# A change to a kernel

A Trainium2 kernel in raw Bass. Each change is traced through the code before it is run; then its result is given, and at the end why.

## The inputs

From the reference program:

~~~python
D_MODEL = 1024
BATCH = 1
SEQ = 256
DEPTH = 1
EPS = 1e-6
NEG_INF = -1e30
FORCE_BONUS = 1e4
NSA_HEADS = 8
NSA_KV_GROUPS = 2
NSA_HPG = NSA_HEADS // NSA_KV_GROUPS
NSA_HEAD_DIM = 64
CMP_BLOCK = 32
CMP_STRIDE = 16
CMP_HIDDEN = 128
SEL_BLOCK = 64
SEL_TOPK = 16
N_LOCAL_FORCED = 2
WINDOW = 512
SEL_Q_CHUNK = 64
Q_BLOCK = 128
MLA_HEADS = 8
MLA_Q_LORA = 256
MLA_KV_LORA = 128
MLA_NOPE_DIM = 64
MLA_ROPE_DIM = 32
MLA_V_DIM = 64
ROPE_THETA = 10000.0
PEER_HEADS = 8
PEER_N_KEYS = 128
PEER_N_EXPERTS = PEER_N_KEYS * PEER_N_KEYS
PEER_QUERY_DIM = 256
PEER_TOPK = 16
PEER_TOKEN_CHUNK = 256
NSA_Q_W = NSA_HEADS * NSA_HEAD_DIM
NSA_KV_W = NSA_KV_GROUPS * NSA_HEAD_DIM
NSA_GATE_W = 3 * NSA_HEADS
MLA_OUT_W = MLA_HEADS * MLA_V_DIM
IN_SPLITS = (NSA_Q_W, NSA_KV_W, NSA_KV_W, NSA_KV_W, NSA_KV_W, NSA_KV_W, NSA_KV_W, NSA_GATE_W,
             MLA_Q_LORA, MLA_KV_LORA, MLA_ROPE_DIM, D_MODEL, D_MODEL)
IN_WIDTH = sum(IN_SPLITS)
~~~

The reference program's inputs, by name, type and shape:

~~~text
x: float32 [1, 256, 1024]
positions: int32 [1, 256]
norm1_g: float32 [1, 1024]
w_in: float32 [1, 1024, 3768]
nsa_cmp_pos_k: float32 [1, 32, 64]
nsa_cmp_w1_k: float32 [1, 2048, 128]
nsa_cmp_w2_k: float32 [1, 128, 64]
nsa_cmp_pos_v: float32 [1, 32, 64]
nsa_cmp_w1_v: float32 [1, 2048, 128]
nsa_cmp_w2_v: float32 [1, 128, 64]
mla_q_norm_g: float32 [1, 256]
mla_kv_norm_g: float32 [1, 128]
mla_w_uq: float32 [1, 256, 768]
mla_w_ukv: float32 [1, 128, 1024]
w_branch_nsa: float32 [1, 512, 1024]
w_branch_mla: float32 [1, 512, 1024]
w_out: float32 [1, 1024, 1024]
norm2_g: float32 [1, 1024]
peer_w_query: float32 [1, 1024, 2048]
peer_sub_keys_1: float32 [1, 128, 128]
peer_sub_keys_2: float32 [1, 128, 128]
peer_expert_down: float32 [1, 16384, 1024]
peer_expert_up: float32 [1, 16384, 1024]
norm_f_g: float32 [1024]
~~~

## The kernel

This version passes the check below. Parts that the changes do not touch are left out, as marked.

~~~python
from contextlib import ExitStack
import numpy as np
import concourse.bass as bass
from concourse import mybir
F32 = mybir.dt.float32
U32 = mybir.dt.uint32
I32 = mybir.dt.int32
ALU = mybir.AluOpType
ACT = mybir.ActivationFunctionType
AXX = mybir.AxisListType.X
P = 128
DM = 1024
TOK = 256
NT = TOK // P
KC = DM // P
HD = 64
NH = 8
# ... lines 18 to 21 left out
TOP = 16
EPS = 1e-6
NEG = -1e30
LOWEST = -3e38
GELU_C = 0.044715
GELU_S = float(np.sqrt(2.0 / np.pi))
RING = 8
SLOTS = TOP
STEPS = 2 * NH
LAST = STEPS - 1
DIAGS = SLOTS
LAG = 5
PICKS = 4
ADDED = (1, 3, 5, 7, 9, 11)
# ... lines 36 to 46 stand in the diff
    def link(self, ins):
        ins.then_inc(self.sem, 1)
        self.n += 1
        self.eng.wait_ge(self.sem, self.turn + self.n)
# ... lines 51 to 57 left out
def up_place(n):
    if n < TAIL:
        return False, n % RING, n // RING + 1
    i = n - TAIL
    turn, i = i // (2 * RING), i % (2 * RING)
    if i % 2:
        return True, i // 2, STEPS * SLOTS // RING + 1 + turn
    slot = (TAIL + i // 2) % RING
    return False, slot, (TAIL + i // 2) // RING + 1 + turn
def block_program(nc, a, out):
    ctx = ExitStack()
    with ctx:
        def sb(name, words, dt=F32):
            return ctx.enter_context(nc.sbuf_tensor(name, [P, words], dt))
        def sem(name):
            return ctx.enter_context(nc.semaphore(name))
        region_q = sb("region_q", 16384)
        region_w = sb("region_w", 16384)
# ... lines 76 to 88 left out
        banks = [ctx.enter_context(nc.psum_tensor(f"bank{i}", [P, 512], F32)) for i in range(4)]
# ... lines 90 to 92 left out
        def view(t, at, *dims):
            n = int(np.prod(dims))
            v = t[:, at:at + n]
            if len(dims) == 2:
                return v.rearrange("p (a b) -> p a b", a=dims[0])
            if len(dims) == 3:
                return v.rearrange("p (a b c) -> p a b c", a=dims[0], b=dims[1])
            return v
        xs = view(x_sb, 0, 2, 1024)
        gt = view(gates, 0, 2, 2048)
        xTv = view(xT, 0, 8, 256)
        gfb = view(xT, 0, 1024)
        oTv = view(oT, 0, 8, 256)
        win = [view(region_q, 4096 * b, 4096) for b in range(2)]
        def chunk(c):
            return win[c % 2][:, 0:8 * CHUNKS[c][1]].rearrange("p (k n) -> p k n", k=KC)
        at = [8192]
        def in_q(*dims):
            v = view(region_q, at[0], *dims)
            at[0] += int(np.prod(dims))
# ... lines 113 to 115 left out
        S_sb = [in_q(2, 256) for _ in range(2)]
        P_sb = [in_q(2, 256) for _ in range(2)]
        PT_sb = [in_q(512) for _ in range(2)]
        o_nsa = [in_q(512) for _ in range(2)]
        o_tmp = in_q(512)
# ... lines 121 to 127 stand in the diff
        at[0] = 4096
        def in_w(*dims):
            v = view(region_w, at[0], *dims)
            at[0] += int(np.prod(dims))
# ... lines 132 to 136 left out
        w1 = [in_w(16, P) for _ in range(2)]
        kvc = [in_w(256) for _ in range(2)]
        kk = [[in_w(256) for _ in range(2)] for _ in range(2)]
        blk = [in_w(16, 32) for _ in range(2)]
        mla_tok = in_w(2, MLA_W)
        ropt = [in_w(12, 16) for _ in range(2)]
        trig = in_w(2, 2, 16)
        ang = in_w(5, 32)
        pos_row = in_w(2, 16)
# ... lines 146 to 153 stand in the diff
            at[0] += int(np.prod(dims))
            return v
        qT = in_b(4, 256)
        keyT = [in_b(256) for _ in range(2)]
        val = [in_b(2, P) for _ in range(2)]
# ... lines 159 to 173 left out
        at[0] = 0
# ... lines 175 to 185 left out
        soft = [in_b(TOP) for _ in range(2)]
        hdn = in_b(TOP)
        gel = in_b(3, TOP)
        cof = [in_b(TOP) for _ in range(2)]
        diag = in_b(DIAGS, P)
        d_stat = in_b(16)
        assert at[0] <= 6400
# ... lines 193 to 197 left out
        x_in = [sem(f"x_in{t}") for t in range(2)]
        win_in = [sem(f"win_in{b}") for b in range(2)]
        win_q_in = sem("win_q_in")
# ... lines 201 to 207 stand in the diff
        rstd1, rstd_mla, rstd2, rstd3 = (sem(n) for n in ("rstd1", "rstd_mla", "rstd2", "rstd3"))
        ssq = [sem(f"ssq_x{t}") for t in range(2)]
        xn_ready = sem("xn_ready")
        xt_mm, xt_cp = sem("xt_mm"), sem("xt_cp")
        a_mm, a_cp = sem("a_mm"), sem("a_cp")
# ... lines 213 to 226 left out
        ot_mm, ot_cp = sem("ot_mm"), sem("ot_cp")
        y_mm, y_used, merged = sem("y_mm"), sem("y_used"), sem("merged")
        mg_mm, mg_cp, wo_mm, h_ready = sem("mg_mm"), sem("mg_cp"), sem("wo_mm"), sem("h_ready")
# ... lines 230 to 233 left out
        dn_in = [sem(f"dn_in{r}") for r in range(RING)]
        up_in = [sem(f"up_in{r}") for r in range(RING)]
# ... lines 236 to 242 left out
        UNITS = [(kind, t, j) for kind in ("sel", "win", "mla") for t in range(2) for j in range(4)]
        def heads(kind, j):
            return (2 * j, 2 * j + 1) if kind == "mla" else (j, 4 + j)
        def rope_quad(h):
# ... lines 247 to 258 stand in the diff
            return ((4, 5), (0, 1))[t][half]
        def xt2_bank(t, half):
            return ((4, 5), (2, 3))[t][half]
# ... lines 262 to 268 stand in the diff
            return 2 * tile_of(s) + half
        w_in = a["w_in"]
        tok_rows = [slice(t * P, (t + 1) * P) for t in range(2)]
        def normed(t, half):
            return gt[:, t, DM + half * 512:DM + (half + 1) * 512]
# ... lines 274 to 280 stand in the diff
        block = ctx.enter_context(nc.Block())
        @block.sync
        def _(sp):
            def load_chunk(c):
                c0, n = CHUNKS[c]
                if c >= 2:
                    sp.wait_ge(a_mm, CHUNK_UNITS[c - 2])
                if c != 3:
                    sp.dma_start(chunk(c), w_in[:, c0:c0 + n].rearrange("(k p) n -> p k n", p=P)).then_inc(win_in[c % 2], 16)
                    return
                pairs = chunk(c).rearrange("p k (j g c) -> p k j g c", j=4, g=2)
                for g in range(2):
                    for k in range(KC):
                        sp.dma_start(pairs[:, k, :, g, :], w_in[k * P:(k + 1) * P, 256 * g:256 * (g + 1)].rearrange(
                            "p (j c) -> p j c", j=4)).then_inc(win_q_in, 16)
            for t in range(2):
                sp.dma_start(xs[:, t, :], a["x"][tok_rows[t], :]).then_inc(x_in[t], 16)
            load_chunk(0)
            load_chunk(1)
            uq = a["w_uq"].rearrange("(k p) (h c) -> p k h c", p=P, h=NH)
            ukv = a["w_ukv"].rearrange("p (h c) -> p h c", h=NH)
            for k in range(2):
                sp.dma_start(w_uqn[:, k, :].rearrange("p (h c) -> p h c", h=NH), uq[:, k, :, 0:HD]).then_inc(mla_w_in, 16)
                sp.dma_start(w_uqp[:, k, :].rearrange("p (h c) -> p h c", h=NH), uq[:, k, :, HD:QKW]).then_inc(mla_w_in, 16)
            sp.dma_start(w_uk.rearrange("p (h c) -> p h c", h=NH), ukv[:, :, 0:HD]).then_inc(mla_w_in, 16)
            sp.dma_start(w_uv.rearrange("p (h c) -> p h c", h=NH), ukv[:, :, HD:2 * HD]).then_inc(mla_w_in, 16)
            for v, name in enumerate(("w1k", "w1v")):
                sp.dma_start(w1[v], a[name].rearrange("(l p) n -> p l n", p=P)).then_inc(cmp_w_in, 16)
            for c in range(2):
                sp.dma_start(w2kd[:, c * HD:(c + 1) * HD], a["w2k"]).then_inc(cmp_w_in, 16)
            sp.dma_start(w2v, a["w2v"]).then_inc(cmp_w_in, 16)
            load_chunk(2)
            for v in range(2):
                sp.wait_ge(a_cp, 3 + v)
                for g in range(2):
                    rows = slice(g * HD, (g + 1) * HD)
# ... lines 317 to 336 stand in the diff
                sp.wait_ge((out_ready, out_act)[half], (2, 1)[half])
                sp.dma_start(out[tok_rows[1], cols[half]], gt[:, 0, cols[half]]).then_inc(out_sem, 16)
            sp.wait_ge(out_sem, 48)
        @block.gpsimd
        def _(pool):
# ... lines 342 to 347 left out
            def rstd(dst, src, n):
                own.link(pool.tensor_scalar(out=dst, in0=src, scalar1=1.0 / n, scalar2=EPS, op0=ALU.mult, op1=ALU.add))
# ... lines 350 to 375 left out
            for t in range(2):
                for part, width in enumerate((256, 128)):
                    pool.wait_ge(ssq_mla, 2 * t + part + 1)
                    rstd(stat[:, 8 + 2 * t + part:9 + 2 * t + part], stat[:, 4 + 2 * t + part:5 + 2 * t + part], width).then_inc(rstd_mla, 1)
# ... lines 380 to 397 left out
            def rstd_h(t):
                pool.wait_ge(ssq2, 2 * t + 2)
                own.link(pool.tensor_tensor(out=stat[:, 16 + t:17 + t], in0=stat[:, 32 + 2 * t:33 + 2 * t],
                                            in1=stat[:, 33 + 2 * t:34 + 2 * t], op=ALU.add))
                rstd(stat[:, 18 + t:19 + t], stat[:, 16 + t:17 + t], DM).then_inc(rstd2, 1)
            rstd_h(0)
            def gather(row, arrived, table, k, s):
                pool.indirect_dma_start(
                    out=row, out_offset=None, in_=table,
                    in_offset=bass.IndirectOffsetOnAxis(ap=chosen[s % PICKS][:, k:k + 1], axis=0)).then_inc(arrived, 16)
            def down(n):
                s, k = n // SLOTS, n % SLOTS
                if k == 0:
# ... lines 411 to 417 stand in the diff
                if n >= TAIL + 2 * RING:
                    pool.wait_ge(up_used, n - 2 * RING + 1)
                elif low:
                    pool.wait_ge(dn_used, (STEPS - 1) * SLOTS + RING + slot + 1)
                elif n >= TAIL:
                    pool.wait_ge(up_used, TAIL - RING + (n - TAIL) // 2 + 1)
# ... lines 424 to 443 stand in the diff
                    pool.wait_ge(ssq3, 1)
                    rstd(stat[:, 26:27], stat[:, 24:25], DM).then_inc(rstd3, 1)
                up(n)
                if n + SLOTS + LAG < STEPS * SLOTS:
                    down(n + SLOTS + LAG)
            pool.wait_ge(ssq3, 2)
            own.link(pool.tensor_scalar(out=stat[:, 25:26], in0=stat[:, 29:30], scalar1=DM * EPS, scalar2=None, op0=ALU.add))
            pool.wait_ge(ssq3, 3)
            own.link(pool.tensor_scalar(out=stat[:, 27:28], in0=stat[:, 28:29], scalar1=stat[:, 25:26], scalar2=1.0 / DM,
                                        op0=ALU.add, op1=ALU.mult))
            pool.tensor_tensor(out=stat[:, 27:28], in0=stat[:, 27:28], in1=stat[:, 63:64], op=ALU.pow).then_inc(rstd3, 1)
        @block.scalar
        def _(act):
            own = Steps(act, own_act)
            def copy(out_, in_, scale=1.0):
                return act.activation(out_, in_, ACT.Copy, scale=scale)
            act.wait_ge(x_in[1], 16)
            act.activation(gt[:, 1, DM:2 * DM], xs[:, 1, :], ACT.Square, accum_out=stat[:, 1:2]).then_inc(ssq[1], 1)
# ... lines 462 to 470 left out
            def a_unit(u, dst, cols=None, scale=1.0):
                act.wait_ge(a_mm, u + 1)
                w = cols or dst.shape[-1]
                return copy(dst, banks[6 + u % 2][:, 0:w], scale)
            for t in range(2):
                a_unit(t, mla_tok[:, t, :]).then_inc(a_cp, 1)
            act.wait_ge(a_cp, 2)
# ... lines 478 to 482 left out
            a_unit(2, kvc[0]).then_inc(a_cp, 1)
            a_unit(3, kvc[1]).then_inc(a_cp, 1)
            a_unit(4, keyT[0]).then_inc(a_cp, 1)
            for t in range(2):
                a_unit(5 + t, val[0][:, t, :]).then_inc(a_cp, 1)
            a_unit(7, keyT[1]).then_inc(a_cp, 1)
            for t in range(2):
                a_unit(8 + t, val[1][:, t, :], P)
                act.activation(nsag[:, t * 24:(t + 1) * 24], banks[6 + (8 + t) % 2][:, P:P + 24], ACT.Tanh, scale=0.5).then_inc(a_cp, 1)
# ... lines 492 to 502 left out
            for j in range(4):
                a_unit(10 + j, qT[:, j, :], scale=HD ** -0.5).then_inc(a_cp, 1)
            for t, b in enumerate((1, 4)):
# ... lines 506 to 508 left out
                copy(peT[:, 2, tok_rows[t]], src[:, 2, :]).then_inc(pe_cp, 1)
            act.wait_ge(hid_u, 1)
            act.activation(cmpw[:, 2, :], cmpw[:, 1, :], ACT.Tanh, scale=GELU_S).then_inc(hid_t, 1)
            gate_tanh(act, 0)
# ... lines 513 to 517 left out
            gate_tanh(act, 1)
            done = 2
            for n, (kind, t, j) in enumerate(UNITS):
# ... lines 521 to 524 left out
                for e, h in enumerate(heads(kind, j)):
                    at_sum = (n // 4) * 8 + h
                    act.activation(P_sb[n % 2][:, e, 0:K], S_sb[n % 2][:, e, 0:K], ACT.Exp,
                                   bias=mxs[:, 4 * (n % 2) + 2 + e:4 * (n % 2) + 3 + e],
                                   accum_out=sums[:, at_sum:at_sum + 1]).then_inc(p_ready, 1)
# ... lines 530 to 536 stand in the diff
                act.wait_ge(ot_mm, b + 1)
                t, part = b % 2, b // 2
                copy(oTv[:, 4 * part:4 * part + 4, tok_rows[t]], banks[b][:, :].rearrange("p (a b) -> p a b", a=4)).then_inc(ot_cp, 1)
            def mergedT_copy(t):
# ... lines 541 to 547 stand in the diff
                    at_sum = 32 + 2 * t + half
                    act.activation(normed(t, half), xs[:, t, cols[half]], ACT.Square, accum_out=stat[:, at_sum:at_sum + 1]).then_inc(ssq2, 1)
            def normedT_copy(t):
                for half in range(2):
                    act.wait_ge(xt2_mm, 2 * t + half + 1)
                    copy(oTv[:, 4 * half:4 * half + 4, tok_rows[t]],
                         banks[xt2_bank(t, half)][:, :].rearrange("p (a b) -> p a b", a=4)).then_inc(xt2_cp, 1)
            def fill_xn(t):
                for half in range(2):
                    if t == 0:
                        act.wait_ge(xt2_cp, 2)
                    else:
                        act.wait_ge(dn_used, NH * SLOTS)
# ... lines 561 to 567 left out
            def softmax_exp(p):
                act.wait_ge(top_ready, p + 1)
                act.activation(soft[p % 2], ts_v, ACT.Exp, bias=d_stat[:, 0:1], accum_out=d_stat[:, 1:2]).then_inc(exp_ready, 1)
            def gelu_tanh(s):
                act.wait_ge(poly_ready, s + 1)
                act.activation(gel[:, 1, :], gel[:, 0, :], ACT.Tanh, scale=GELU_S).then_inc(tanh_ready, 1)
            def diagonal(k, s):
                if k == 0:
                    act.wait_ge(cof_ready, s + 1)
                if s > 0:
                    act.wait_ge(up_used, (s - 1) * SLOTS + k + 1)
                act.activation(diag[:, k, :], ident[:, :], ACT.Copy, scale=cof[s % 2][:, k:k + 1]).then_inc(diag_ready, 1)
            mergedT_copy(0)
            square_h(0)
            normedT_copy(0)
# ... lines 583 to 595 stand in the diff
                    diagonal(k, s)
                if s == 0:
                    query_copy(3)
# ... lines 599 to 602 left out
                if s == NH + 1:
                    act.wait_ge(hy_ready, 1)
                    act.activation(gt[:, 0, 0:DM], xs[:, 0, :], ACT.Square, accum_out=stat[:, 24:25]).then_inc(ssq3, 1)
                if s + 2 < STEPS:
                    softmax_exp(s + 2)
                if s + 4 < STEPS:
# ... lines 609 to 623 left out
            copy(gt[:, 0, cols[1]], gt[:, 0, cols[1]], stat[:, 27:28]).then_inc(out_act, 1)
        @block.vector
        def _(dve):
# ... lines 627 to 629 left out
            dve.tensor_tensor_reduce(out=gt[:, 0, DM:2 * DM], in0=xs[:, 0, :], in1=xs[:, 0, :], scale=1.0, scalar=0.0,
                                     op0=ALU.mult, op1=ALU.add, accum_out=stat[:, 0:1]).then_inc(ssq[0], 1)
            for t in range(2):
                dve.wait_ge(rstd1, t + 1)
                dve.tensor_scalar(out=gt[:, t, 0:DM], in0=xs[:, t, :], scalar1=stat[:, 2 + t:3 + t], scalar2=None, op0=ALU.mult).then_inc(xn_ready, 1)
# ... lines 635 to 676 left out
            for v in range(2):
                for g in range(2):
                    dve.tensor_tensor(out=blk[v][:, :, 16 * g:16 * g + 15],
                                      in0=bc(kk[v][g][:, 0:1], [[2, 16], [16, 15]]),
                                      in1=bc(pos_row[:, v, 0:1], [[1, 16], [0, 15]]), op=ALU.add).then_inc(blk_ready, 1)
# ... lines 682 to 684 left out
            for t in range(2):
# ... lines 686 to 702 left out
                dve.tensor_tensor(out=x2, in0=x2, in1=ropt[0], op=ALU.add).then_inc(own_dve, 1)
# ... lines 704 to 722 left out
            dve.wait_ge(a_cp, 10)
# ... lines 724 to 752 left out
            def combine(gi):
                kind, t, _ = UNITS[4 * gi]
# ... lines 755 to 763 left out
                dve.tensor_tensor(out=o_nsa[t], in0=o_nsa[t], in1=o_tmp, op=ALU.add).then_inc(o_done, 1)
                dve.wait_ge(o_done, gi + 1)
            N = len(UNITS)
            for n in range(N + 3):
                if 2 <= n < N + 2:
                    m = n - 2
                    w = 2 * (UNITS[m][1] + 1) * P
# ... lines 771 to 774 left out
                if n < N:
                    kind, t, j = UNITS[n]
# ... lines 777 to 780 left out
                    for e, h in enumerate(heads(kind, j)):
                        bias = maskM[:, t * P:t * P + K] if kind == "mla" else biasN[:, h, t * P:t * P + K]
                        m = 4 * (n % 2) + e
                        dve.tensor_tensor_reduce(out=S_sb[n % 2][:, e, 0:K], in0=banks[e][:, 0:K], in1=bias,
                                                 scale=1.0, scalar=LOWEST, op0=ALU.add, op1=ALU.max, accum_out=mxs[:, m:m + 1]).then_inc(own_dve, 1)
                        own.n += 1
                    dve.wait_ge(own_dve, own.n)
                    m = 4 * (n % 2)
# ... lines 789 to 801 stand in the diff
                dve.tensor_tensor(out=part, in0=part, in1=normed(t, half), op=ALU.add).then_inc(merged, 1)
            def residual(t):
                for half in range(2):
                    dve.wait_ge(wo_mm, 2 * t + half + 1)
                    part = xs[:, t, cols[half]]
                    dve.tensor_tensor(out=part, in0=part, in1=banks[wo_bank(t, half)][:, :], op=ALU.add).then_inc(h_ready, 1)
# ... lines 808 to 812 left out
            for n in range(3):
                gated(0, n)
            merge(0, 0)
            gated(0, 3)
            merge(0, 1)
# ... lines 818 to 824 stand in the diff
                yield
                own.wait()
                for values, index, src, scratch in searches:
                    own.mark(dve.match_replace(scratch, values[:, 0:8], src, LOWEST))
                for values, index, src, scratch in searches:
                    own.mark(dve.max_index(index[:, 0:8], values[:, 0:8], src))
                yield
                own.wait()
                for values, index, src, scratch in searches:
# ... lines 834 to 836 left out
                for values, index, src, scratch in searches:
                    own.mark(dve.max_index(index[:, 8:16], values[:, 8:16], scratch))
                yield
            def choose(p):
                dve.wait_ge(key_mm, p + 1)
                yield from top16(*[(top_v[:, half, :], top_i[:, half * TOP:(half + 1) * TOP],
                                    banks[7][:, half * NK:(half + 1) * NK], scrap[:, half * NK:(half + 1) * NK])
                                   for half in range(2)])
                own.wait()
                dve.tensor_copy(top_if.rearrange("p a b -> p (a b)"), top_i[:, :]).then_inc(keys_read, 1)
                own.mark(dve.tensor_tensor(out=cand.rearrange("p (a b) -> p a b", a=TOP), in0=bc(top_v[:, 0, 0:1], [[1, TOP], [0, TOP]]),
                                           in1=bc(top_v[:, 1, 0:1], [[0, TOP], [1, TOP]]), op=ALU.add))
                yield
                own.wait()
                if p > 0:
                    dve.wait_ge(exp_ready, p)
                yield from top16((ts_v, pos_i, cand, scrap2))
                own.wait()
                dve.tensor_scalar(out=d_stat[:, 0:1], in0=ts_v[:, 0:1], scalar1=-1.0, scalar2=None, op0=ALU.mult).then_inc(top_ready, 1)
                own.mark(dve.tensor_scalar(out=ab_i[:, 0:TOP], in0=pos_i[:, :], scalar1=4, scalar2=None, op0=ALU.logical_shift_right))
                own.mark(dve.tensor_scalar(out=ab_i[:, TOP:2 * TOP], in0=pos_i[:, :], scalar1=15, scalar2=None, op0=ALU.bitwise_and))
                yield
                own.wait()
                own.mark(dve.tensor_copy(ab_f.rearrange("p a b -> p (a b)"), ab_i[:, :]))
                yield
                own.wait()
                hot4 = hot.rearrange("p (h a b) -> p h a b", h=2, a=TOP)
                own.mark(dve.tensor_tensor(out=hot4, in0=bc(ab_f[:, 0, 0:1], [[TOP, 2], [1, TOP], [0, TOP]]),
                                           in1=bc(io16[:, 0:1], [[0, 2], [0, TOP], [1, TOP]]), op=ALU.is_equal))
                yield
                own.wait()
                dve.wait_ge(keys_read, p + 1)
                own.mark(dve.tensor_tensor(out=hot4, in0=hot4, in1=bc(top_if[:, 0, 0:1], [[TOP, 2], [0, TOP], [1, TOP]]), op=ALU.mult))
                yield
                own.wait()
                own.mark(dve.tensor_reduce(out=r12.rearrange("p h a -> p (h a)"), in_=hot.rearrange("p (q b) -> p q b", b=TOP), axis=AXX, op=ALU.add))
                yield
                own.wait()
                if p >= PICKS:
                    dve.wait_ge(up_used, (p - PICKS + 1) * SLOTS)
                dve.scalar_tensor_tensor(out=chosen[p % PICKS][:, :], in0=r12[:, 0, :], scalar=float(NK), in1=r12[:, 1, :],
# ... lines 878 to 883 stand in the diff
                link(dve.reciprocal(d_stat[:, 2:3], d_stat[:, 1:2]))
# ... lines 885 to 891 stand in the diff
                dve.wait_ge(dn_used, (s + 1) * SLOTS)
                link(dve.tensor_tensor(out=gel[:, 0, :], in0=hdn, in1=hdn, op=ALU.mult))
                link(dve.tensor_scalar(out=gel[:, 0, :], in0=gel[:, 0, :], scalar1=GELU_C, scalar2=1.0, op0=ALU.mult, op1=ALU.add))
                dve.tensor_tensor(out=gel[:, 0, :], in0=gel[:, 0, :], in1=hdn, op=ALU.mult).then_inc(poly_ready, 1)
                dve.wait_ge(tanh_ready, s + 1)
                link(dve.scalar_tensor_tensor(out=gel[:, 2, :], in0=gel[:, 1, :], scalar=1.0, in1=hdn, op0=ALU.add, op1=ALU.mult))
                if s >= 2:
                    dve.wait_ge(diag_ready, (s - 1) * SLOTS)
                dve.tensor_tensor(out=cof[s % 2], in0=gel[:, 2, :], in1=soft[s % 2], op=ALU.mult).then_inc(cof_ready, 1)
            def add_y(t, half):
                part = xs[:, t, cols[half]]
                return dve.tensor_tensor(out=part, in0=part, in1=banks[2 * t + half][:, :], op=ALU.add)
            def add_row(k, at=slice(0, DM)):
                arrived, count = up_landed(LAST * SLOTS + k)
                dve.wait_ge(arrived, count)
                return dve.scalar_tensor_tensor(out=xs[:, 1, at], in0=up_row(LAST * SLOTS + k, at), scalar=cof[1][:, k:k + 1],
                                                in1=xs[:, 1, at], op0=ALU.mult, op1=ALU.add)
            def norm_f(t, at=slice(0, DM)):
                dve.scalar_tensor_tensor(out=xs[:, t, at], in0=xs[:, t, at], scalar=stat[:, 26 + t:27 + t], in1=gfb[:, at],
                                         op0=ALU.mult, op1=ALU.mult).then_inc(out_ready, 1)
# ... lines 912 to 937 stand in the diff
                        dve.wait_ge(up_used, NH * SLOTS)
                        own.mark(add_y(0, 0))
                        own.mark(add_y(0, 1))
                        own.wait()
                        dve.engine_nop().then_inc(hy_ready, 1)
                    if s == NH + 4 and k == 8:
                        dve.wait_ge(gf_in, 16)
# ... lines 945 to 947 left out
                if s + 1 < STEPS:
# ... lines 949 to 954 left out
            dve.wait_ge(up_used, LAST * SLOTS + len(WEIGHED))
# ... lines 956 to 962 left out
            dve.tensor_tensor(out=gt[:, 0, cols[1]], in0=xs[:, 1, cols[1]], in1=gfb[:, cols[1]], op=ALU.mult).then_inc(hg_ready, 1)
# ... lines 964 to 969 left out
        def _(pe):
            idn = ident[:, :]
            def mm(out_, lhsT, rhs, start=True, stop=True):
                return pe.matmul(out_, lhsT, rhs, start=start, stop=stop)
# ... lines 974 to 986 left out
            def a_bank():
                u = unit[0]
                if u >= 2:
                    pe.wait_ge(a_cp, u - 1)
                unit[0] += 1
                return banks[6 + u % 2]
            def transposed(w, rows):
                b = a_bank()
                for k in range(KC):
                    last = mm(b[:, 0:TOK], rows(w[:, k, :]), xTv[:, k, :], k == 0, k == KC - 1)
                return last.then_inc(a_mm, 1)
            def by_token(w, t, c0, n):
                b = a_bank()
                for k in range(KC):
                    last = mm(b[:, 0:n], xTv[:, k, tok_rows[t]], w[:, k, c0:c0 + n], k == 0, k == KC - 1)
                return last.then_inc(a_mm, 1)
            def arrived(c):
                pe.wait_ge(win_in[c % 2], 16 * (c // 2 + (0 if c % 2 and c > 3 else 1)))
            gate_done = [0]
            def gate_step(upto):
# ... lines 1007 to 1018 stand in the diff
            arrived(0)
            for t in range(2):
                pe.wait_ge(xt_cp, 2 * t + 2)
                by_token(chunk(0), t, 0, MLA_W)
            arrived(1)
            for b in range(3):
                transposed(chunk(1), lambda w, b=b: w[:, b * P:(b + 1) * P])
            for t in range(2):
                by_token(chunk(1), t, 384, P)
# ... lines 1028 to 1032 left out
            arrived(2)
            transposed(chunk(2), lambda w: w[:, 0:P])
            for t in range(2):
                by_token(chunk(2), t, P, P + 24)
# ... lines 1037 to 1057 left out
            for t, b in enumerate((3, 0)):
# ... lines 1059 to 1062 left out
                mm(banks[b][:, :], mlaT[:, 2, tok_rows[t]], w_uv).then_inc(j_mm, 1)
            pe.wait_ge(win_q_in, 16 * 2 * KC)
# ... lines 1065 to 1085 left out
            mm(banks[2][:, 0:32], w2kd, cmpw[:, 4, 0:32]).then_inc(kc_mm, 1)
            mm(banks[2][:, 64:128], hvrep, w2v).then_inc(kc_mm, 1)
# ... lines 1088 to 1109 left out
            for t in range(2):
                pe.wait_ge(ptc_cp, t + 1)
                mm(banks[4 + t][:, :], PTc[:, t * P:(t + 1) * P], VBD).then_inc(oc_mm, 1)
            def scores(n):
# ... lines 1114 to 1124 left out
                if rope_part:
                    for e, h in enumerate(heads(kind, j)):
                        at_ = 32 * rope_quad(h)
# ... lines 1128 to 1131 left out
            def turn(n):
# ... lines 1133 to 1138 left out
                for e in range(2):
                    for c in range(t + 1):
                        at_ = (e * (t + 1) + c) * P
                        last = tr(banks[2 + n % 2][:, at_:at_ + P], P_sb[n % 2][:, e, c * P:(c + 1) * P])
                last.then_inc(pt_mm, 1)
            def values(n):
# ... lines 1145 to 1152 left out
                for e, h in enumerate(heads(kind, j)):
                    for c in range(t + 1):
                        at_ = (e * (t + 1) + c) * P
# ... lines 1156 to 1168 left out
            pe.wait_ge(a_cp, 14)
# ... lines 1170 to 1189 left out
            def branch(t, n):
                part, half = n // 2, n % 2
                pe.wait_ge(ot_cp, 2 * part + t + 1)
                for k in range(4):
                    last = mm(banks[y_bank(t, n)][:, :], oTv[:, 4 * part + k, tok_rows[t]],
                              (wbn, wbm)[part][:, k, half * 512:(half + 1) * 512], k == 0, k == 3)
                last.then_inc(y_mm, 1)
            def mergedT(t):
                for half in range(2):
                    pe.wait_ge(merged, 2 * t + half + 1)
                    for k in range(4):
                        last = tr(banks[mg_bank(t, half)][:, k * P:(k + 1) * P], gt[:, t, (4 * half + k) * P:(4 * half + k + 1) * P])
                    last.then_inc(mg_mm, 1)
            def w_out(t):
                pe.wait_ge(mg_cp, 2 * t + 2)
                for half in range(2):
                    for k in range(KC):
                        last = mm(banks[wo_bank(t, half)][:, :], xTv[:, k, tok_rows[t]], wo[:, k, half * 512:(half + 1) * 512], k == 0, k == KC - 1)
                    last.then_inc(wo_mm, 1)
            def normedT(t):
                for half in range(2):
                    pe.wait_ge(xt2_ready, 2 * t + half + 1)
                    for k in range(4):
                        last = tr(banks[xt2_bank(t, half)][:, k * P:(k + 1) * P],
                                  gt[:, t, DM + (4 * half + k) * P:DM + (4 * half + k + 1) * P])
                    last.then_inc(xt2_mm, 1)
            def query(p):
# ... lines 1217 to 1224 stand in the diff
                if p > 0:
                    pe.wait_ge(qt_cp, p)
                for half in range(2):
                    last = tr(banks[6][:, 256 + half * P:256 + (half + 1) * P], q_tok[:, half * P:(half + 1) * P])
                last.then_inc(qt_mm, 1)
            def key_scores(p):
                pe.wait_ge(qt_cp, p + 1)
                if p > 0:
                    pe.wait_ge(keys_read, p)
                for half in range(2):
                    last = mm(banks[7][:, half * P:(half + 1) * P], q_T[:, half * P:(half + 1) * P], skT[:, half * P:(half + 1) * P])
                last.then_inc(key_mm, 1)
            def weigh(k, s, start=False, stop=(), nth=None):
                pe.wait_ge(diag_ready, s * SLOTS + (k if nth is None else nth) + 1)
                n = s * SLOTS + k
                arrived, count = up_landed(n)
                pe.wait_ge(arrived, count)
                for half in range(2):
                    last = mm(banks[expert_bank(s, half)][:, :], diag[:, k, :], up_row(n, cols[half]), start, half in stop)
                last.then_inc(up_used, 1)
            def weigh_half(k, nth, stop):
                pe.wait_ge(diag_ready, LAST * SLOTS + nth + 1)
                n = LAST * SLOTS + k
                arrived, count = up_landed(n)
                pe.wait_ge(arrived, count)
# ... lines 1250 to 1256 stand in the diff
            for n in range(1, 4):
                branch(0, n)
# ... lines 1259 to 1283 stand in the diff
                    weigh(k, s, start=k == 0 and s % NH == 0, stop=(0, 1) if k == SLOTS - 1 and s == NH - 1 else ())
                    if s == 0 and k == 1:
                        query(3)
                    if s == 0 and k == 2:
                        queryT(3)
                    if s == 0 and k == 3:
                        key_scores(3)
# ... lines 1291 to 1294 left out
                    if s + 4 < STEPS:
                        if k == 5:
                            query(s + 4)
                        if k == 6:
                            queryT(s + 4)
                        if k == 12:
                            key_scores(s + 4)
# ... lines 1302 to 1327 left out
~~~

## The check

Each version is built for the chip and then run in the instruction-level simulator with its race detector on. The run must end, and the outputs must be finite and agree with the reference within bounds. A version can fail by a data race, a semaphore race, a deadlock, NaN or inf, wrong values, a read of memory that it has not written, or a refusal by the build. The simulator fills memory that was never written with NaN and refuses most reads of bytes that still belong to an earlier tile. The race detector takes semaphore waits and drains, with what follows from them, as order. Queue order serves between TensorE's matmuls and transposes, except in the row-tile case below; on another engine it does not order a compute instruction's write after an earlier compute instruction's read, whatever the distance. It also counts as data races, when nothing orders them, two engines on one PSUM bank and 32-partition quadrant, reads included; two matmuls from different row tiles of one tiling mode into one bank and quadrant; and two Pool instructions in which different Q7 cores both read or both write the same 16 partitions, the cores being counted from each operand's start partition. A wait on an engine's compute instruction covers its earlier compute instructions. Most reads of SBUF or PSUM bytes last written under another tensor's name are refused, padding included.

## Change 1, to the kernel above

~~~diff
--- before.py
+++ after.py
@@ -36,11 +36,12 @@
 HALVED = (13, 14, 15)
 WEIGHED = [k for k in range(SLOTS) if k not in ADDED + HALVED]
 TAIL = STEPS * SLOTS - SLOTS - LAG
+HEAD = SLOTS + LAG - RING
 C_KCMP, C_VCMP, C_KSEL, C_VSEL, C_KWIN, C_VWIN, C_GATE, C_CQ, C_GN = (
     512, 640, 768, 896, 1024, 1152, 1280, 1304, 1720)
 MLA_W = 416
 CHUNKS = [(C_CQ, MLA_W), (C_KCMP, 512), (C_KWIN, 280), (0, 512)] + [(C_GN + 512 * c, 512) for c in range(4)]
-CHUNK_UNITS = (2, 7, 10, 14, 16, 18, 20, 22)
+CHUNK_UNITS = (2, 7, 10, 14, 16, 18, 21, 22)
 class Steps:
     def __init__(self, eng, sem):
         self.eng, self.sem, self.n, self.turn = eng, sem, 0, 0
@@ -121,7 +122,8 @@
         sk_in = o_tmp[:, 0:256]
         Sc = o_tmp[:, 256:512]
         assert at[0] <= 16384
-        wq = view(region_q, 0, KC, 2048)
+        wq01 = view(region_q, 8192, KC, 512)
+        wq23 = view(region_q, 4096, KC, 512)
         wbn = view(region_w, 0, 4, 1024)
         wbm = view(region_w, 4096, 4, 1024)
         wo = view(region_w, 8192, KC, 1024)
@@ -146,8 +148,9 @@
         w2kd, w2v, hvrep = sb("w2kd", P)[:, :], sb("w2v", HD)[:, :], sb("hvrep", P)[:, :]
         cmpw = view(sb("cmpw", 320), 0, 5, 64)
         assert at[0] <= 16384
-        ring_dn = view(region_w, 0, RING, 1024)
-        ring_up = view(region_w, 8192, RING, 1024)
+        wq47 = view(region_w, 8192, KC, 1024)
+        ring_dn = [view(region_q, 12288 + 1024 * r, 1024) for r in range(4)] + [view(region_q, 1024 * r, 1024) for r in range(4)]
+        ring_up = view(region_w, 0, RING, 1024)
         at[0] = 0
         def in_b(*dims):
             v = view(pool_bd, at[0], *dims)
@@ -201,7 +204,8 @@
         g1_in = sem("g1_in")
         vec_in, mla_w_in, cmp_w_in, g2_in, sk_sem, pos_in = (sem(n) for n in (
             "vec_in", "mla_w_in", "cmp_w_in", "g2_in", "sk_sem", "pos_in"))
-        wbn_in, wbm_in, wo_in, wq_in, gf_in = (sem(n) for n in ("wbn_in", "wbm_in", "wo_in", "wq_in", "gf_in"))
+        wbn_in, wbm_in, wo_in, gf_in = (sem(n) for n in ("wbn_in", "wbm_in", "wo_in", "gf_in"))
+        wq01_in, wq23_in, wq47_in = (sem(n) for n in ("wq01_in", "wq23_in", "wq47_in"))
         kk_in = sem("kk_in")
         id_ready, mask_ready, const_ready = sem("id_ready"), sem("mask_ready"), sem("const_ready")
         sk_mm, sk_cp = sem("sk_mm"), sem("sk_cp")
@@ -247,12 +251,16 @@
             return 2 * (h % 2) + h // 2 % 2
         GATE_MM = 4 * NT * KC
         GATE_HID, GATE_CMP, GATE_PRE = 11, 18, 20
+        GATES = ((0, 0), (0, 1), (1, 0), (1, 1), (2, 0), (3, 0), (2, 1), (3, 1))
+        GATE_EARLY = 6 * KC
         def gate_upto(n):
-            return min(GATE_MM, GATE_PRE + (GATE_MM - GATE_PRE) * (n + 1) // (len(UNITS) + 1))
+            return min(GATE_EARLY, GATE_PRE + (GATE_EARLY - GATE_PRE) * (n + 1) // (len(UNITS) + 1))
+        def gate_bank(v):
+            return 6 + v % 2 if v < 6 else v - 6
         def gate_tanh(act, v):
-            c, t = v // 2, v % 2
+            c, t = GATES[v]
             act.wait_ge(a_mm, 14 + v + 1)
-            act.activation(gt[:, t, 512 * c:512 * (c + 1)], banks[6 + v % 2][:, :], ACT.Tanh, scale=0.5).then_inc(a_cp, 1)
+            act.activation(gt[:, t, 512 * c:512 * (c + 1)], banks[gate_bank(v)][:, :], ACT.Tanh, scale=0.5).then_inc(a_cp, 1)
         def view_trig_in(v):
             return v[:, 3:5, :].rearrange("p c (t f) -> p c t f", t=2)
         def mg_bank(t, half):
@@ -262,7 +270,7 @@
         def wo_bank(t, half):
             return 2 + half
         def y_bank(t, n):
-            return ((4, 6, 7, 5), (0, 1, 2, 3))[t][n]
+            return ((4, 0, 1, 5), (0, 1, 2, 3))[t][n]
         def tile_of(s):
             return s // NH
         def expert_bank(s, half):
@@ -274,7 +282,7 @@
         cols = [slice(half * 512, (half + 1) * 512) for half in range(2)]
         def up_row(n, at=slice(0, DM)):
             low, slot, _ = up_place(n)
-            return (ring_dn if low else ring_up)[:, slot, at]
+            return ring_dn[slot][:, at] if low else ring_up[:, slot, at]
         def up_landed(n):
             low, slot, count = up_place(n)
             return (dn_in if low else up_in)[slot], 16 * count
@@ -317,20 +325,25 @@
                     sp.dma_start(kk[v][g][0:HD, :], kvc[v][rows, :]).then_inc(kk_in, 16)
                     sp.dma_start(kk[v][g][HD:P, 0:TOK - 1], kvc[v][rows, 1:TOK]).then_inc(kk_in, 16)
             load_chunk(3)
-            for c in range(4, 8):
-                load_chunk(c)
-                if c == 5:
-                    sp.dma_start(wbn, a["wb_nsa"].rearrange("(k p) n -> p k n", p=P)).then_inc(wbn_in, 16)
+            load_chunk(4)
+            load_chunk(5)
+            sp.dma_start(wbn, a["wb_nsa"].rearrange("(k p) n -> p k n", p=P)).then_inc(wbn_in, 16)
             sp.wait_ge(pe_cp, 2)
             sp.wait_ge(vbd_ready, 1)
             sp.wait_ge(kc_cp, 1)
             sp.dma_start(wbm, a["wb_mla"].rearrange("(k p) n -> p k n", p=P)).then_inc(wbm_in, 16)
+            load_chunk(6)
             sp.dma_start(wo, a["w_out"].rearrange("(k p) n -> p k n", p=P)).then_inc(wo_in, 16)
+            load_chunk(7)
+            def query_columns(first, heads):
+                return a["w_query"][:, first * 256:(first + heads) * 256].rearrange("(k p) n -> p k n", p=P)
             sp.wait_ge(ot_cp, 4)
+            sp.dma_start(wq01, query_columns(0, 2)).then_inc(wq01_in, 16)
             sp.wait_ge(a_mm, CHUNK_UNITS[-1])
-            sp.dma_start(wq, a["w_query"].rearrange("(k p) n -> p k n", p=P)).then_inc(wq_in, 16)
+            sp.dma_start(wq23, query_columns(2, 2)).then_inc(wq23_in, 16)
             sp.wait_ge(wo_mm, 4)
             sp.dma_start(gfb, a["norm_f_g"].rearrange("(o n) -> o n", o=1).broadcast_to([P, DM])).then_inc(gf_in, 16)
+            sp.dma_start(wq47, query_columns(4, 4)).then_inc(wq47_in, 16)
             sp.wait_ge(out_ready, 1)
             sp.dma_start(out[tok_rows[0], :], xs[:, 0, :]).then_inc(out_sem, 16)
             for half in range(2):
@@ -411,7 +424,7 @@
                     pool.wait_ge(chosen_ready, s + 1)
                 if n >= RING:
                     pool.wait_ge(dn_used, n - RING + 1)
-                gather(ring_dn[:, k % RING, :], dn_in[k % RING], a["expert_down"], k, s)
+                gather(ring_dn[k % RING], dn_in[k % RING], a["expert_down"], k, s)
             def up(n):
                 s, k = n // SLOTS, n % SLOTS
                 low, slot, turn = up_place(n)
@@ -424,20 +437,22 @@
                 elif n >= RING:
                     pool.wait_ge(up_used, n - RING + 1)
                 gather(up_row(n), up_landed(n)[0], a["expert_up"], k, s)
-            pool.wait_ge(y_mm, 6)
-            for n in range(SLOTS):
+            pool.wait_ge(ot_cp, 4)
+            for n in range(RING):
+                if n == RING // 2:
+                    pool.wait_ge(a_mm, CHUNK_UNITS[-2])
+                down(n)
+            done = RING
+            for n in range(HEAD):
+                if n == 0:
+                    pool.wait_ge(y_mm, 6)
                 if n == RING // 2:
                     pool.wait_ge(y_mm, 8)
-                down(n)
-            pool.wait_ge(wo_mm, 4)
-            for n in range(LAG):
                 up(n)
-                down(SLOTS + n)
-            for n in range(LAG, 2 * LAG):
-                up(n)
-                down(SLOTS + 2 * n - LAG)
-                down(SLOTS + 2 * n - LAG + 1)
-            for n in range(2 * LAG, STEPS * SLOTS):
+                down(done)
+                down(done + 1)
+                done += 2
+            for n in range(HEAD, STEPS * SLOTS):
                 if n == SLOTS:
                     rstd_h(1)
                 if n == 10 * SLOTS:
@@ -530,7 +545,7 @@
                 while KC * (done + 1) <= gate_upto(n - 1):
                     gate_tanh(act, done)
                     done += 1
-            while done < 8:
+            while done < 6:
                 gate_tanh(act, done)
                 done += 1
             for b in range(4):
@@ -541,7 +556,7 @@
                 for half in range(2):
                     act.wait_ge(mg_mm, 2 * t + half + 1)
                     copy(xTv[:, 4 * half:4 * half + 4, tok_rows[t]],
-                         banks[mg_bank(t, half)][:, :].rearrange("p (a b) -> p a b", a=4)).then_inc(mg_cp, 1)
+                         banks[mg_bank(t, half)][:, :].rearrange("p (a b) -> p a b", a=4), 0.5).then_inc(mg_cp, 1)
             def square_h(t):
                 for half in range(2):
                     act.wait_ge(h_ready, 2 * t + half + 1)
@@ -583,13 +598,15 @@
             query_copy(0)
             queryT_copy(0)
             fill_xn(0)
-            softmax_exp(0)
             query_copy(1)
             queryT_copy(1)
-            mergedT_copy(1)
+            gate_tanh(act, 6)
+            softmax_exp(0)
+            gate_tanh(act, 7)
             softmax_exp(1)
             query_copy(2)
             queryT_copy(2)
+            mergedT_copy(1)
             gelu_tanh(0)
             for s in range(LAST):
                 for k in range(SLOTS):
@@ -789,13 +806,12 @@
                     dve.tensor_scalar(out=mxs[:, m + 2:m + 4], in0=mxs[:, m:m + 2], scalar1=-1.0, scalar2=None, op0=ALU.mult).then_inc(s_max, 1)
                 if n >= 6 and (n - 6) % 4 == 0:
                     combine((n - 6) // 4)
-            dve.wait_ge(a_cp, 22)
-            for t in range(2):
-                link(dve.tensor_scalar(out=gt[:, t, :], in0=gt[:, t, :], scalar1=0.5, scalar2=0.5, op0=ALU.mult, op1=ALU.add))
             def gated(t, n):
+                dve.wait_ge(a_cp, 14 + GATES.index((n, t)) + 1)
                 dve.wait_ge(y_mm, 4 * t + n + 1)
                 part = gt[:, t, n * 512:(n + 1) * 512]
-                dve.tensor_tensor(out=part, in0=part, in1=banks[y_bank(t, n)][:, :], op=ALU.mult).then_inc(y_used, 1)
+                dve.scalar_tensor_tensor(out=part, in0=part, scalar=1.0, in1=banks[y_bank(t, n)][:, :], op0=ALU.add,
+                                         op1=ALU.mult).then_inc(y_used, 1)
             def merge(t, half):
                 dve.wait_ge(y_used, 4 * t + half + 3)
                 part = gt[:, t, cols[half]]
@@ -818,7 +834,6 @@
             dve.wait_ge(g2_in, 16)
             residual(0)
             norm2(0)
-            gated(1, 0)
             def top16(*searches):
                 for values, index, src, scratch in searches:
                     own.mark(dve.max(values[:, 0:8], src))
@@ -878,6 +893,7 @@
                                          op0=ALU.mult, op1=ALU.add).then_inc(chosen_ready, 1)
                 yield
             CHOOSE_TURNS = 15
+            EARLY_TURNS = 7
             AHEAD = 7
             def softmax(p):
                 dve.wait_ge(exp_ready, p + 1)
@@ -885,7 +901,7 @@
                 link(dve.tensor_scalar(out=soft[p % 2], in0=soft[p % 2], scalar1=d_stat[:, 2:3], scalar2=0.5, op0=ALU.mult, op1=ALU.mult))
             def dot(k, s):
                 dve.wait_ge(dn_in[k % RING], (2 * s + k // RING + 1) * 16)
-                row = ring_dn[:, k % RING, :]
+                row = ring_dn[k % RING]
                 dve.tensor_tensor_reduce(out=row, in0=xn_ps[:, :], in1=row, scale=1.0, scalar=0.0,
                                          op0=ALU.mult, op1=ALU.add, accum_out=hdn[:, k:k + 1]).then_inc(dn_used, 1)
             def coefficients(s):
@@ -912,26 +928,29 @@
             for _ in choose(0):
                 pass
             softmax(0)
-            for n in range(1, 4):
-                gated(1, n)
-            for half in range(2):
-                merge(1, half)
-            picking = None
+            picking = choose(1)
+            for _ in range(EARLY_TURNS):
+                next(picking)
             for s in range(STEPS):
                 if tile_of(s) != tile_of(s - 1) or s == 0:
                     dve.wait_ge(xn_in, 2 * tile_of(s) + 2)
-                if s < 2:
-                    picking = choose(s + 1)
+                if s == 1:
+                    picking = choose(2)
                 for k in range(SLOTS):
                     dot(k, s)
                     if s >= 2 and k == SLOTS - AHEAD:
                         picking = choose(s + 2) if s + 2 < STEPS else None
                     if s == 1 and k == SLOTS - AHEAD:
                         picking = choose(3)
-                    if picking is not None and (s > 0 or k > 0):
+                    if picking is not None:
                         next(picking, None)
-                        if s < 2 and k < CHOOSE_TURNS // 2 + 2 - s:
+                        if s < 2 and k < CHOOSE_TURNS // 2 + 1:
                             next(picking, None)
+                    if s == 0 and k == 9:
+                        for n in range(4):
+                            gated(1, n)
+                        for half in range(2):
+                            merge(1, half)
                     if s == 2 and k == 8:
                         norm2(1)
                     if s == NH + 1 and k == 8:
@@ -1007,12 +1026,12 @@
                 while gate_done[0] < upto:
                     m = gate_done[0]
                     v, k = m // KC, m % KC
-                    c, t = v // 2, v % 2
+                    c, t = GATES[v]
                     if k == 0:
                         if t == 0:
                             arrived(4 + c)
                         a_bank()
-                    last = mm(banks[6 + v % 2][:, :], xTv[:, k, tok_rows[t]], chunk(4 + c)[:, k, :], k == 0, k == KC - 1)
+                    last = mm(banks[gate_bank(v)][:, :], xTv[:, k, tok_rows[t]], chunk(4 + c)[:, k, :], k == 0, k == KC - 1)
                     if k == KC - 1:
                         last.then_inc(a_mm, 1)
                     gate_done[0] += 1
@@ -1217,8 +1236,11 @@
                 t, head = tile_of(p), p % NH
                 if p > 0:
                     pe.wait_ge(q_cp, p)
+                w, first, arrived = ((wq01, 0, wq01_in), (wq23, 2, wq23_in), (wq47, 4, wq47_in), (wq47, 4, wq47_in))[head // 2]
+                pe.wait_ge(arrived, 16)
+                at_ = (head - first) * 256
                 for k in range(KC):
-                    last = mm(banks[6][:, 0:256], oTv[:, k, tok_rows[t]], wq[:, k, head * 256:(head + 1) * 256], k == 0, k == KC - 1)
+                    last = mm(banks[6][:, 0:256], oTv[:, k, tok_rows[t]], w[:, k, at_:at_ + 256], k == 0, k == KC - 1)
                 last.then_inc(q_mm, 1)
             def queryT(p):
                 pe.wait_ge(q_cp, p + 1)
@@ -1250,7 +1272,6 @@
                 return mm(banks[expert_bank(LAST, 0)][:, :], diag[:, k, :], up_row(n, cols[0]), False, stop)
             pe.wait_ge(wbn_in, 16)
             pe.wait_ge(wbm_in, 16)
-            pe.wait_ge(a_cp, 22)
             branch(0, 0)
             pe.wait_ge(pt_cp, N)
             outputT(3)
@@ -1259,25 +1280,32 @@
             mergedT(0)
             pe.wait_ge(wo_in, 16)
             w_out(0)
-            branch(1, 0)
+            gate_step(GATE_EARLY + 4)
             normedT(0)
+            gate_step(GATE_EARLY + 5)
             pe.wait_ge(xt2_cp, 2)
-            pe.wait_ge(wq_in, 16)
             query(0)
+            gate_step(GATE_EARLY + 6)
             queryT(0)
+            gate_step(GATE_EARLY + 7)
             key_scores(0)
+            query(1)
+            gate_step(GATE_EARLY + 8)
+            queryT(1)
+            gate_step(GATE_EARLY + 9)
+            key_scores(1)
+            gate_step(GATE_MM)
             pe.wait_ge(h_ready, 2)
-            for n in range(1, 4):
+            for n in range(4):
+                if n < 2:
+                    pe.wait_ge(a_cp, 21 + n)
                 branch(1, n)
-            query(1)
-            queryT(1)
-            mergedT(1)
-            key_scores(1)
-            pe.wait_ge(y_used, 8)
-            w_out(1)
             query(2)
             queryT(2)
             key_scores(2)
+            mergedT(1)
+            pe.wait_ge(y_used, 8)
+            w_out(1)
             pe.wait_ge(mg_cp, 4)
             for s in range(LAST):
                 for k in range(SLOTS):
~~~

### Trace

1. Hunks in order.
- `HEAD = 16+5-8 = 13`; `CHUNK_UNITS[6]` goes from 20 to 21.
- `wq` splits into `wq01` (region_q 8192..12287), `wq23` (region_q 4096..8191) and `wq47` (region_w 8192..16383).
- `ring_dn` moves to region_q 12288..16383 and 0..4095. `ring_up` moves to region_w 0..8191.
- Three semaphores replace `wq_in`.
- `GATES` reorders the gate units, `GATE_EARLY = 48`, and gates 6 and 7 go to banks 0 and 1. `y_bank(0)` becomes 4, 0, 1, 5.
- The SP load order changes, and Pool's gather prologue is rewritten.
- ACT gets late gates, a 0.5 scale and moved copies. DVE fuses the gating and moves the tile 1 merge into step 0.
- PE interleaves the last gates with queries 0 and 1.

2. Gate data. Units 14+v follow (0,0),(0,1),(1,0),(1,1),(2,0),(3,0),(2,1),(3,1). Chunk 4 ends at a_mm 16, chunk 5 at 18, chunk 6 with v=6 at 21, chunk 7 with v=7 at 22. `CHUNK_UNITS` (…16, 18, 21, 22) agrees. `arrived(6)` asks win_in[0] for 64 and `arrived(7)` asks win_in[1] for 48, since chunk 3 counts elsewhere. Both match.

3. Does `mergedT_copy(0)` overwrite xT before the late gates read it? It writes `tok_rows[0]`, while v=6 and v=7 both have t=1. `mergedT_copy(1)` stands on ACT after `gate_tanh(act, 7)`, which waits for a_mm 22. `gfb`, which aliases xT, waits for wo_mm 4. The late reads are safe.

4. Banks 0 and 1. `branch(0,1)` writes bank 0 after ot_cp 1 and `branch(0,2)` writes bank 1 after ot_cp 3, so ACT has emptied both. Gate 6 starts bank 0 after `w_out(0)`. The preceding `mergedT(0)` waited for merged 2, and `merge(0,1)` waits for y_used 4, so all tile 0 products are read. `branch(1,0)` waits for a_cp 21 and `branch(1,1)` for a_cp 22, the counts of `gate_tanh` 6 and 7. `mergedT(1)` then reuses banks 0 and 1 after merged 3 and 4, and the expert sums start after mg_cp 4.

5. Banks 6 and 7 held gates 4 and 5. Gate 6's `a_bank` is u=20 and waits for a_cp 19, which is gate 4, before `query(0)` writes bank 6. `key_scores(0)` writes bank 7 after qt_cp 1; ACT issued gate 5's tanh earlier, and a wait covers earlier instructions. `query(1)` and `query(2)` follow `key_scores(0)` and `key_scores(1)`, so `queryT_copy` has left bank 6 each time.

6. The removed `a_cp, 22` waits. On PE, bank 4 for `branch(0,0)` was last an attention output; the lines of `outputT` and `values` are left out, but the branch still waits for ot_cp 1 and the removed wait counted gate copies out of banks 6 and 7. On DVE, `gated` waits for `14 + GATES.index((n, t)) + 1`: 15, 17, 19, 20 for tile 0 and 16, 18, 21, 22 for tile 1. Each is that gate's own count.

7. Values. The sigmoid is 0.5·(tanh+1). `gated` forms (tanh+1)·y, `merge` adds two of them, and the 0.5 is applied once in `mergedT_copy`. Correct. `scalar_tensor_tensor` has one PSUM tensor input, which agrees with the Trainium skill's page on PSUM, where VectorE may take at most one.

8. Region_q reuse. `wq01` and `ring_dn[0..3]` cover S, P, PT, o_nsa and o_tmp. Both writers wait for ot_cp 4. PE waited `pt_cp, N` before `outputT(3)`, and ACT's exps precede its copies; `outputT`'s own wait is unprinted, yet it must follow the last combine to transpose its result. `ring_dn[4..7]` covers window 0, whose last reader is gate 6, and Pool waits `CHUNK_UNITS[-2]` = 21. `wq23` covers window 1 and waits for 22.

9. Region_w reuse. `ring_up` slots 0..3 cover `wbn`, whose last readers are `branch(1,0)` and `branch(1,1)`: y_mm 6. Slots 4..7 cover `wbm`: y_mm 8 at n=4. `wq47` covers `wo` after wo_mm 4. The load of `wbm` no longer waits for a_mm 18. Does anything in region_w live that long? The weights and compression buffers are consumed before kc_mm on PE, the rope data before pe_cp 2, and both waits remain (`pe_cp, 2`, `vbd_ready`, `kc_cp`).

10. Pool's counts. The first loop issues downs 0..7. For n=0 it does `up(0)`, down 8 and 9; for n=4 downs 16 and 17; for n=12 downs 32 and 33, done=34. The main loop at n=13 asks `down(13+21)` = 34. No row is missed or repeated.

11. Could Pool stall DVE? DVE stops at k=9 for y_mm 8. Dots 8 and 9 need downs 8 and 9, issued after y_mm 6, and y_mm 8 depends on no dot. `down(16)` needs chosen_ready 2: `choose(1)` gets 7 turns early and two per k, so its 15th comes at k=3. `up(8)` waits for up_used 1 with downs 0..23 issued, so all of step 0's dots can run. Where `coefficients(0)` is called is left out; of the dots it needs only 0..15, and as far as Pool's gathers go any place before dot 8 of step 1 suffices.

12. The cross-engine circle. DVE `softmax(0)` needs exp_ready 1, so ACT needs gate 6, so a_mm 21, so PE through `query(1)` and `gate_step(GATE_EARLY + 8)`. PE there waits only for q_cp, qt_cp and a_cp 19, which ACT passes first. `key_scores(1)` needs keys_read 1 from `choose(0)`. `softmax_exp(1)` needs top_ready 2, raised at k=1 after downs 0 and 1. `query_copy(2)` needs PE past `branch(1,3)`, which needs a_cp 22 and h_ready 2. `mergedT(1)` needs merged 4, reached at k=9. Nothing closes a cycle.

13. Query weights. Heads 0 and 1 use offsets 0 and 256 in `wq01`, heads 2 and 3 the same in `wq23`, and heads 4..7 offsets 0..768 in `wq47`; each waits for its own semaphore at 16. `query(4)` comes in step 0 at k=5, after `w_out(1)` let SP load `wq47`. The local name `arrived` shadows the outer function only inside `query`.

14. Weighing. The riskiest new access is the gather into `ring_dn[4..7]` over window 0 while the late gates run; `pool.wait_ge(a_mm, CHUNK_UNITS[-2])` with 21 closes it. What remains open is the unprinted placement of `coefficients` and the attention-tail waits. The forecast is a pass.

Verdict before the run: it passes the check (chance of passing: 77 in 100).

### Result

The version passed the check. It also gave the right result on a Trainium2 chip.

## Why change 1 passed

A near version failed with a data race:

~~~text
RaceCondition: Single-core race (core 0)
WRITE(region_q) without proper synchronization with prior op READ(region_q) which is PE instruction #562, but this WRITE is only synchronized with PE instructions through #553. The current op is SDMA packets on SWDGE queue 0 (qPoolDynamic) engines 0,1,2,3,4,5,6,7,8,9,10,11,12,13,14,15 (#9 on engine 0).
Prior Instruction I-6025 :  PE Matmult out=[dt.float32@bank0_set:[[512, 128], [1, 512]]] in=[dt.float32@region_q_set+3584:[[16384, 128], [1, 512]], dt.float32@xT_set+1920:[[2048, 128], [1, 128]]] start_tensor_calc=False stop_tensor_calc=True tile_size=(128, 128) tile_position=(0, 0)  update:S[a_mm]++1
[cut]
~~~

From that version to this one:

~~~diff
--- before.py
+++ after.py
@@ -42,5 +42,5 @@
 MLA_W = 416
 CHUNKS = [(C_CQ, MLA_W), (C_KCMP, 512), (C_KWIN, 280), (0, 512)] + [(C_GN + 512 * c, 512) for c in range(4)]
-CHUNK_UNITS = (2, 7, 10, 14, 16, 18, 20, 22)
+CHUNK_UNITS = (2, 7, 10, 14, 16, 18, 21, 22)
 class Steps:
     def __init__(self, eng, sem):
~~~

The easiest place to break is the new home of the gathered rows. `ring_dn[4..7]` is region_q 0..4095, which is also window 0, where chunk 6 of the gate weights sits.

The new `GATES` order puts (2,1) at v=6, so the last read of chunk 6 ends at a_mm 14+6+1 = 21. Count 20 is now gate 5, (3,0), a read of chunk 7.

Pool holds the gathers back with `pool.wait_ge(a_mm, CHUNK_UNITS[-2])`, placed at `n == RING // 2` before downs 4..7. Entry 6 must therefore be 21. No chunk 8 is loaded, so in the printed lines this Pool wait is the only use of that entry.

The near version differs only in having 20 there. Its message names a PE matmul reading region_q+3584 and xT+1920 into bank 0, updating a_mm. Since 3584 = 7·512 and 1920 = 7·256+128, this is k=7 of tile 1, the closing matmul of gate 6. The unordered write is a Pool-queue DMA into region_q; the message does not name the row, but the read covers region_q 3584..4095, and of the printed gather rows only `ring_dn[7]` (3072..4095) overlaps it.

The rule is the check's: a semaphore wait orders only what it covers. A wait for 20 leaves gate 6 open, and a wait for 21 covers it.

The trace in hindsight. The forecast was right, and by the real cause. Steps 2, 8 and 14 decided it: chunk 6 ends at a_mm 21, gate 6 is the last reader of window 0, and Pool waits for 21.

Step 12 is false in "PE there waits only for q_cp, qt_cp and a_cp 19": PE also waits there for `xt2_ready`, `pe.wait_ge(xt2_cp, 2)` and `wq01_in` at 16. None of these closes a cycle.

Steps 6, 8, 9 and 11 leaned on left-out lines: the bank use of `outputT` and `values`, the wait in `outputT`, the last uses of the compression and rope data, and the place of `coefficients`. The pass settles these for the simulator, and the chip run gave the right result.

To carry over. When work units are reordered and a buffer is reused behind a table of unit counts, recompute each entry as the count of the last unit that reads that buffer, and check every wait that indexes the table, including those on other queues.
